# A change to a kernel

A Trainium2 kernel in raw Bass for eight cores. Each change is traced through the code before it is run; then its result is given, and at the end why.

## The inputs

From the reference program:

~~~python
D_MODEL = 2048
BATCH = 1
SEQ = 512
DEPTH = 1
MIX_WIDTH = D_MODEL
GLA_HEADS = 4
GLA_DV = MIX_WIDTH // 2 // GLA_HEADS
GLA_DK = GLA_DV // 2
GLA_RANK = 16
GLA_TAU = 16.0
GLA_CHUNK = 64
ATT_HEADS = 16
ATT_HD = (MIX_WIDTH - GLA_HEADS * GLA_DV) // ATT_HEADS
DILATED_PATTERNS = ((128, 1), (512, 4), (2048, 16))
PEER_NKEYS = 128
PEER_EXPERTS = PEER_NKEYS * PEER_NKEYS
PEER_HEADS = 8
PEER_TOPK = 16
PEER_DQ = 256
PEER_TOKEN_BLOCK = 64
EPS = 1e-6
NEG = -1e30
GLA_QK = GLA_HEADS * GLA_DK
GLA_V = GLA_HEADS * GLA_DV
ATT_W = ATT_HEADS * ATT_HD
IN_SPLITS = (GLA_QK, GLA_QK, GLA_V, GLA_V, GLA_RANK, GLA_RANK, ATT_W, ATT_W, ATT_W)
IN_WIDTH = sum(IN_SPLITS)
kernel_name = "hymba_gla_dilated_peer_encoder"
_drawn_inputs = setup_inputs
def setup_inputs(seed: int = 0) -> dict:
    key = jax.random.key(seed)
    ks = jax.random.split(key, 20)
    nrm = lambda k, shape, scale: jax.random.normal(k, shape, jnp.float32) * scale
    L = DEPTH
    return {
        "x": nrm(ks[0], (BATCH, SEQ, D_MODEL), 1.0),
        "norm1_g": 1.0 + nrm(ks[1], (L, D_MODEL), 0.02),
        "w_in": nrm(ks[2], (L, D_MODEL, IN_WIDTH), D_MODEL ** -0.5),
        "gla_gate_up_f": nrm(ks[3], (L, GLA_RANK, GLA_QK), GLA_RANK ** -0.5),
        "gla_gate_bias_f": nrm(ks[4], (L, GLA_QK), 0.1),
        "gla_gate_up_b": nrm(ks[5], (L, GLA_RANK, GLA_QK), GLA_RANK ** -0.5),
        "gla_gate_bias_b": nrm(ks[6], (L, GLA_QK), 0.1),
        "gla_norm_g": 1.0 + nrm(ks[7], (L, GLA_DV), 0.02),
        "att_norm_g": 1.0 + nrm(ks[8], (L, ATT_W), 0.02),
        "w_out": nrm(ks[9], (L, MIX_WIDTH, D_MODEL), MIX_WIDTH ** -0.5),
        "norm2_g": 1.0 + nrm(ks[10], (L, D_MODEL), 0.02),
        "peer_w_q": nrm(ks[11], (L, D_MODEL, PEER_HEADS * PEER_DQ), D_MODEL ** -0.5),
        "peer_sub_keys": nrm(ks[12], (L, PEER_HEADS, 2, PEER_NKEYS, PEER_DQ // 2), (PEER_DQ // 2) ** -0.5),
        "peer_u": nrm(ks[13], (L, PEER_EXPERTS, D_MODEL), D_MODEL ** -0.5),
        "peer_v": nrm(ks[14], (L, PEER_EXPERTS, D_MODEL), 0.5),
        "final_norm_g": 1.0 + nrm(ks[15], (D_MODEL,), 0.02),
    }
def setup_inputs(seed=0):
    import zlib
    import numpy as np
    out = dict(_drawn_inputs(seed))
    spreads = {}
    factors = {}
    for name, (base, spread) in spreads.items():
        noise = np.random.default_rng([zlib.crc32(name.encode()), seed]).standard_normal(out[name].shape)
        drawn = base * np.exp(spread * noise) if base else spread * noise
        out[name] = __import__('jax').numpy.asarray(drawn.astype(out[name].dtype))
    for name, factor in factors.items():
        out[name] = (out[name] * factor).astype(out[name].dtype)
    return out
~~~

## The kernel

This version passes the check below. Parts that the changes do not touch are left out, as marked.

~~~python
from contextlib import ExitStack
import concourse.bass as bass
import numpy as np
from concourse import mybir
F32 = mybir.dt.float32
F32R = mybir.dt.float32r
U32 = mybir.dt.uint32
ALU = mybir.AluOpType
ACT = mybir.ActivationFunctionType
AX = mybir.AxisListType
CORES = 8
P = 128
# ... lines 13 to 17 left out
D = 2048
KD = D // P
HEADS, DK, DV, RANK = 4, 128, 256, 16
DVT = DV // P
ATT_HEADS, HD = 16, 64
PAIRS = ATT_HEADS // 2
NKEYS, PEER_HEADS, TOPK = 128, 8, 16
# ... lines 25 to 28 left out
LOW = -3.0e38
BLOCK = 512
# ... lines 31 to 38 left out
def places(name):
    return tuple(m for m, n in enumerate(ORDER) if n == name)
M_AV, M_GV = (places("av0"), places("av1")), (places("gv0"), places("gv1"))
M_GATE, M_GK, M_AK, M_AB, M_XT = places("gate")[0], places("gk"), places("ak"), places("ab"), places("xt")
M_GQ, M_GR0, M_GR1, M_AQ0, M_AQ1 = OWN_JOBS = (places("gq"), places("gr0"), places("gr1"), places("aq0"), places("aq1"))
OWN_BANKS = (4, 5, 4, 5, 4)
HEAD_BANKS = (3, 0, 1, 2)
M_OG, M_OA, M_Q = places("og"), places("oa"), places("q")[0]
H_END = M_OA[-1]
SPLIT = sorted([M_GATE, *M_GK, *M_AK, *M_AB, *M_XT, *M_AV[0], *M_AV[1]])
# ... lines 49 to 54 stand in the diff
TURN_Q = (M_Q + LAST,) + tuple(min(M_Q + 4 * b + 4, NTILES - 1) for b in range(1, HEAD_BLOCKS))
KEY_Q = (M_Q + LAST,) + tuple(min(M_Q + 4 * b + 5, NTILES - 1) for b in range(1, HEAD_BLOCKS))
WARM_UP = 26
EARLY_DOTS = 4
EIGHT = TOPK // 2
ROUNDS = HEAD_BLOCKS * TOPK
H_BANKS, ATT_BANKS = (0, 1), (2, 3)
N2_BANKS = (6, 7, 0, 1)
GATHERS = [("u", r) for r in range(TOPK)]
for _r in range(ROUNDS - TOPK):
    GATHERS += [("v", _r), ("u", _r + TOPK)]
GATHERS += [("v", _r) for _r in range(ROUNDS - TOPK, ROUNDS)]
C_IDN, C_FOLD = 0, P
C_N1 = 2 * P
C_N2, C_ATT, C_GLA = C_N1 + KD, C_N1 + 2 * KD, C_N1 + 2 * KD + PAIRS
C_SLOPE = C_GLA + DVT
C_EARLIER, C_LATER = C_SLOPE + PAIRS, C_SLOPE + PAIRS + TT
C_COUNT = C_LATER + TT
C_BACK = C_COUNT + TOPK
NCONST = C_BACK + 2
HALF = T // 2
BLOCK_TOKENS = 2 * OWN
# ... lines 77 to 81 left out
HALF_VALUES = AT * BLOCK
VALUES = HALF_VALUES + 2 * TT * HEADS * OWN
def bank_of(m):
    if m >= M_Q:
        return 2 + (m - M_Q) // 4 % 2
    for job, bank in zip(OWN_JOBS, OWN_BANKS):
        if m in job:
            return bank
    for job, bank in zip(M_GV, (5, 4)):
# ... lines 91 to 102 left out
RING = 9
# ... lines 104 to 111 left out
FREE_AFTER = {RING: M_AB[2], RING + 1: M_AB[2], RING + 2: M_AB[3], RING + 3: M_AB[3], PART_0: M_AB[0], PART_4: M_AB[0],
# ... lines 113 to 120 left out
def all_places():
    free, found = [(-1, p) for p in range(RING)] + [(m, p) for p, m in FREE_AFTER.items()], []
# ... lines 123 to 137 left out
class Chain:
    def __init__(self, eng, sem):
        self.eng, self.sem, self.n = eng, sem, 0
    def __call__(self, ins):
        self.after(self.mark(ins))
    def mark(self, ins):
        self.n += 1
        ins.then_inc(self.sem, 1)
        return self.n
    def after(self, n):
        self.eng.wait_ge(self.sem, n)
def layer(nc, x_t, x_tok, x_own, weights, gate_w, peer_u, peer_v, sub_keys, table, gate_up, gate_mask, gate_add, scan_mask, dist, count,
          gain_f, out):
    with ExitStack() as ctx:
        def sb(name, shape, dt=F32):
            return ctx.enter_context(nc.sbuf_tensor(name, shape, dt))
        def sem(name):
            return ctx.enter_context(nc.semaphore(name))
        psum = ctx.enter_context(nc.psum_tensor("psum", [P, 8, T], F32))
# ... lines 157 to 219 left out
        x_out, gain_f_t, gain_row = work[:, 0:1024], work[:, 1024:2048], work[0:1, 3072:5120]
# ... lines 221 to 227 left out
        tk_in, tk_cut = [tk(n).rearrange("p (c k) -> p c k", c=2) for n in (0, 1)]
        pair_sum, pair_cut = tk(2), tk(3)
        picked = tk(4, 512).rearrange("p (c a b) -> p c a b", a=TOPK, b=TOPK)
        tiny = tk(6).rearrange("p (n k) -> p n k", k=TOPK)
        val, idx, idx_f = tiny[:, 0:2], tiny[:, 2:4].bitcast(U32), tiny[:, 4:6]
        top, place, place_2, place_f = tiny[:, 6], tiny[:, 8].bitcast(U32), tiny[:, 9:11].bitcast(U32), tiny[:, 11:13]
        sel, expert_f = tiny[:, 13:15], tiny[:, 15]
        q_t = tk(7)
        experts = tk(8)[:, 0:ROUNDS].bitcast(U32)
        gates, dots, weight, gelu = [tk(8)[:, 64 * n:64 * n + 64] for n in (1, 2, 3)] + [tk(9)[:, 0:64]]
        top_exp = tk(9)[:, 64:64 + ROUNDS]
        count_up = const[:, C_COUNT:C_COUNT + TOPK]
        small = tk(9)[:, 192:208]
        ss, r2, tk_neg, tk_sum, tk_inv = small[:, 0:2], small[:, 4:5], small[:, 5:6], small[:, 6:7], small[:, 7:8]
        ss_f, r_f, unused_root = small[:, 8:10], small[:, 12:13], small[:, 13:14]
        s_raw = [sem(f"s_raw{n}") for n in range(SLOTS)]
        s_gather = [sem(f"s_gather{n}") for n in range(FIRST_ONCE)]
        s_first_hi, s_first_lo, s_gain_table = sem("s_first_hi"), sem("s_first_lo"), sem("s_gain_table")
        s_w_hi, s_w_lo, s_tile_done = sem("s_w_hi"), sem("s_w_lo"), sem("s_tile_done")
        s_table, s_gate_tables, s_att_tables, s_late_tables = [sem(n) for n in (
            "s_table", "s_gate_tables", "s_att_tables", "s_late_tables")]
        s_ones, s_act_hi, s_act_lo, s_own_x = sem("s_ones"), sem("s_act_hi"), sem("s_act_lo"), sem("s_own_x")
        s_x_square, s_x_added, s_r_sums, s_inverse, s_rms, s_r_twice = [sem(n) for n in (
            "s_x_square", "s_x_added", "s_r_sums", "s_inverse", "s_rms", "s_r_twice")]
        s_vector_step, s_scalar_step, s_pool_step = sem("s_vector_step"), sem("s_scalar_step"), sem("s_pool_step")
        s_rows_taken, s_turned, s_gq, s_gr, s_silu, s_aq_zero, s_aq = [sem(n) for n in (
            "s_rows_taken", "s_turned", "s_gq", "s_gr", "s_silu", "s_aq_zero", "s_aq")]
        s_gate_taken, s_ext, s_z, s_gate_log, s_la, s_cum, s_decay = [sem(n) for n in (
            "s_gate_taken", "s_ext", "s_z", "s_gate_log", "s_la", "s_cum", "s_decay")]
        s_v_rows, s_decayed, s_scores, s_at_copied, s_at_masked = [sem(n) for n in (
            "s_v_rows", "s_decayed", "s_scores", "s_at_copied", "s_at_masked")]
        s_weighed, s_mix, s_mix_hi, s_mix_lo, s_half_mixed, s_mixed = [sem(n) for n in (
            "s_weighed", "s_mix", "s_mix_hi", "s_mix_lo", "s_half_mixed", "s_mixed")]
        s_head_square, s_head_inverse, s_head_rms, s_gla_y = [sem(n) for n in (
            "s_head_square", "s_head_inverse", "s_head_rms", "s_gla_y")]
        s_ak_taken, s_logits, s_biased, s_max, s_probs, s_probs_turned, s_counted, s_prob_sum = [sem(n) for n in (
            "s_ak_taken", "s_logits", "s_biased", "s_max", "s_probs", "s_probs_turned", "s_counted", "s_prob_sum")]
        s_values, s_y_gained, s_y_att = sem("s_values"), sem("s_y_gained"), sem("s_y_att")
        s_att_square, s_att_sum, s_att_inverse, s_att_rms, s_att_out = [sem(n) for n in (
            "s_att_square", "s_att_sum", "s_att_inverse", "s_att_rms", "s_att_out")]
        s_residual, s_h_part, s_h_rows, s_h_turned, s_h_summed, s_h_gain, s_h_square, s_square_folded, s_n2_turned = [sem(n) for n in (
            "s_residual", "s_h_part", "s_h_rows", "s_h_turned", "s_h_summed", "s_h_gain", "s_h_square", "s_square_folded", "s_n2_turned")]
        s_n2_inverse, s_n2_rms, s_n2, s_q_rows, s_q_turned, s_q_t, s_key_scores, s_key_taken = [sem(n) for n in (
            "s_n2_inverse", "s_n2_rms", "s_n2", "s_q_rows", "s_q_turned", "s_q_t", "s_key_scores", "s_key_taken")]
# ... lines 272 to 279 stand in the diff
        def gathered(eng, g):
            n = FIRST_GATHER + g
            eng.wait_ge(s_gather[place_of(n)], 16 * uses(n))
        def buffer(n):
            p = place_of(n)
            if p >= FIRST_PART:
                part = (*PARTS, *ONCE_PARTS)[p - FIRST_PART]
                return late[:, D * part:D * (part + 1)]
            return ring[:, p] if p < RING else ring_more[:, FREED[p - RING]]
        def place_free(eng, n):
# ... lines 290 to 293 left out
            elif last < FIRST_GATHER:
# ... lines 295 to 300 left out
                elif m in SPLIT:
                    eng.wait_ge(s_w_lo, SPLIT.index(m))
                else:
                    eng.wait_ge(s_tile_done, m + 1)
            else:
                what, r = GATHERS[last - FIRST_GATHER]
                eng.wait_ge(s_dot if what == "u" else s_v_round, r + 1)
        @block.sync
        def _(sp):
            for n in range(FIRST_GATHER):
                place_free(sp, n)
# ... lines 312 to 314 left out
                elif m in M_XT:
                    src = x_tok[M_XT.index(m)]
                else:
                    src = gate_w if m == M_GATE else weights[m - sum(t < m for t in (M_GATE, *M_XT))]
# ... lines 319 to 327 stand in the diff
            link = Chain(pool, s_pool_step)
            pool.wait_ge(s_x_square, 2)
            pool.dma_start(up, gate_up).then_inc(s_gate_tables, 16)
# ... lines 331 to 334 left out
            nc.gpsimd.tensor_tensor(own_x[:, :, :], act_hi[:, :, 0:OWN].bitcast(F32), act_lo[:, :, 0:OWN].bitcast(F32), ALU.add).then_inc(s_own_x, 1)
# ... lines 336 to 340 left out
                                                pattern=[[1 - 2 * d, OWN]], channel_multiplier=2 * d - 1).then_inc(s_at_masked, 1)
            pool.wait_ge(s_mix_lo, HEADS)
            pool.dma_start(dist_t, dist).then_inc(s_att_tables, 16)
# ... lines 344 to 356 stand in the diff
            for g, (what, r) in enumerate(GATHERS):
                n = FIRST_GATHER + g
                pool.wait_ge(s_experts, r // EIGHT + 1)
# ... lines 360 to 363 left out
        def _(eng):
            link = Chain(eng, s_scalar_step)
            def split(m):
                n, w = turn_of(m), SPLIT.index(m)
# ... lines 368 to 371 left out
            def root(dst, inverted, count_of, done):
                eng.wait_ge(inverted, count_of)
                nc.scalar.activation(dst, dst, ACT.Sqrt).then_inc(done, 1)
# ... lines 375 to 382 left out
            def value_rows(b):
                eng.wait_ge(s_rms, 1)
                eng.wait_ge(s_tile_done, M_AV[b][-1] + 1)
                for s in range(AT):
                    nc.scalar.activation(vbuf[:, HALF_VALUES * b + BLOCK * s:HALF_VALUES * b + BLOCK * (s + 1)], psum[:, s], ACT.Copy, scale=r_tok[:, s:s + 1]).then_inc(s_v_rows, 1)
# ... lines 388 to 395 left out
            def gate_exps(h):
# ... lines 397 to 406 left out
                nc.scalar.activation(decay[:, n], decay[:, n], ACT.Exp, scale=1.0 / TAU).then_inc(s_decay, 1)
            def copy_at(h):
# ... lines 409 to 413 left out
                for b in range(2):
                    nc.scalar.activation(at[:, b], psum[0:OWN, HEAD_BANKS[h], HALF * b:HALF * b + P].rearrange("p (d q) -> p d q", q=OWN),
                                         ACT.Copy, scale=r_twice[0:OWN, 2 * b:2 * b + 1]).then_inc(s_at_copied, 1)
# ... lines 417 to 424 left out
            def head_rows(b):
                root(g_r[:, b:b + 1], s_head_inverse, b + 1, s_head_rms)
                eng.wait_ge(s_head_rms, b + 1)
                nc.scalar.activation(rows[:, 0:256], psum[:, bank_of(M_GV[b][0]), 0:DV], ACT.Copy, scale=g_r[:, b:b + 1]).then_inc(s_rows_taken, 1)
# ... lines 429 to 431 left out
            def top_exps(b):
                eng.wait_ge(s_top, b + 1)
                nc.scalar.activation(top_exp[:, TOPK * b:TOPK * (b + 1)], top, ACT.Exp, bias=tk_neg, scale=r2, accum_out=tk_sum).then_inc(s_top_exp, 1)
# ... lines 435 to 438 left out
            def features_hi(k):
                nc.scalar.activation(act_hi[:, k], buffer(turn_of_features(k // QUARTER))[:, BLOCK * (k % QUARTER):BLOCK * (k % QUARTER + 1)],
                                     ACT.Copy, scale=const[:, C_N1 + k:C_N1 + k + 1]).then_inc(s_act_hi, 1)
# ... lines 442 to 501 left out
            split(M_AK[0])
            value_rows(1)
            split(M_AK[1])
# ... lines 505 to 507 left out
            split(M_AK[2])
            exps(1)
            split(M_AK[3])
# ... lines 511 to 515 left out
            for a in range(ALONE, PAIRS):
                exps(a)
            root(a_r, s_att_inverse, 1, s_att_rms)
            for i in range(2):
                eng.wait_ge(s_h_rows, i + 1)
                if i:
# ... lines 522 to 529 stand in the diff
                        eng.wait_ge(s_q_turned, b) if b else eng.wait_ge(s_turned, len(OWN_JOBS) + 2)
                        nc.scalar.copy(rows[:, :], psum[:, bank_of(M_Q + 4 * b)]).then_inc(s_q_rows, 1)
                        if 1 <= b < 3:
                            top_exps(b - 1)
                    if m == TURN_Q[b]:
                        eng.wait_ge(s_q_turned, b + 1)
                        if b:
# ... lines 537 to 542 stand in the diff
                            nc.scalar.activation(n2[:, BLOCK * j:BLOCK * (j + 1)], psum[:, N2_BANKS[j]], ACT.Copy, scale=r2).then_inc(s_n2, 1)
            for b in range(HEAD_BLOCKS):
                if b < 2:
                    top_exps(2 + b)
                c = slice(TOPK * b, TOPK * (b + 1))
                eng.wait_ge(s_dot, TOPK * (b + 1))
                nc.scalar.activation(gelu[:, c], dots[:, c], ACT.Gelu).then_inc(s_gelu, 1)
            for i in range(2):
                eng.wait_ge(s_gain_spread, i + 1)
                nc.scalar.copy(gain_f_t[:, BLOCK * i:BLOCK * (i + 1)], psum[:, 2 + i]).then_inc(s_gain_rows, 1)
            eng.wait_ge(s_n2_rms, 1)
            nc.scalar.activation(unused_root, r2, ACT.Sqrt)
            for i in range(2):
                eng.wait_ge(s_v_round, ROUNDS + i)
                if i:
# ... lines 558 to 563 stand in the diff
                return [w[:, SPLIT.index(m) % 2].rearrange("p (k c) -> p k c", c=columns) for w in (w_hi, w_lo)]
            def column_tile(m):
                hi, lo = parts(m, P)
# ... lines 567 to 582 left out
            def four_columns_tile(m, q):
                hi, lo = parts(m, BLOCK)
                for i in range(QUARTER):
                    between(m, i)
                    k = QUARTER * q + i
                    for j in (3, 0, 1, 2):
                        o, c = psum[:, AB_BANKS[j], 0:SEEN], slice(P * j, P * (j + 1))
                        if k == 0:
                            pe.wait_ge((s_biased, s_counted, s_y_att, s_ak_taken)[j], ALONE)
# ... lines 592 to 595 left out
            def row_tile(m, q):
                hi, lo = parts(m, BLOCK)
# ... lines 598 to 657 left out
            def before(m):
# ... lines 659 to 693 left out
                elif m in M_OA:
                    if m == M_OA[0]:
                        pe.wait_ge(s_ak_taken, 2)
                    pe.wait_ge(s_y_gained, M_OA.index(m) + 1)
                elif M_Q <= m < M_Q + QUARTER:
                    pe.wait_ge(s_h_gain, m - M_Q + 1)
                elif m > M_Q + 4 and (m - M_Q) % 4 == 0:
                    pe.wait_ge(s_q_rows, (m - M_Q) // 4 - 1)
            def between(m, k):
# ... lines 703 to 722 left out
                elif m == M_XT[2] and k == 2:
                    turn(3)
                elif m == M_AV[1][1] and k == 1:
# ... lines 726 to 744 stand in the diff
                elif m == M_OG[2]:
                    pair_a(3)
                elif m == M_OA[2]:
                    pair_b(3)
                elif m == M_OG[3]:
                    pair_c(3)
                elif m == M_OA[3]:
                    pair_a(4)
                elif m == M_OG[4]:
                    pair_a(5)
                elif m == M_OG[5]:
                    pair_b(4)
                    pair_a(6)
                elif m == M_OG[6]:
                    pair_c(4)
                    pair_b(5)
                    pair_a(7)
                elif m == M_OG[7]:
                    pair_c(5)
                    pair_b(6)
                elif m == M_OA[4]:
                    pair_c(6)
                    pair_b(7)
                elif m == M_OA[5]:
                    pair_c(7)
                elif m == M_OA[6]:
                    pe.wait_ge(s_att_square, 1)
                    for e in range(2):
                        last = nc.tensor.matmul(psum[OWN * e:OWN * (e + 1), 5, P:P + 1], att_sq, ones[:, 0:1], start=True, stop=True)
                    last.then_inc(s_att_sum, 1)
                elif m == H_END:
                    for i in range(2):
                        turn_h(i)
            def tile(m):
                if m in SPLIT[1:]:
                    pe.wait_ge(s_w_lo, SPLIT.index(m))
# ... lines 781 to 846 left out
            def pair_b(a):
                pe.wait_ge(s_probs, a + 1)
                if a == ALONE:
                    pe.wait_ge(s_ak_taken, ALONE + 2)
# ... lines 851 to 855 left out
            def pair_c(a):
                pe.wait_ge(s_counted, a + 1)
                if a == ALONE:
                    pe.wait_ge(s_ak_taken, ALONE + 3)
# ... lines 860 to 864 left out
                def probs(s, e):
                    return prob_t[a % 2][:, P * s + OWN * e:P * s + OWN * (e + 1)]
                halves = [slice(HD * e, HD * (e + 1)) for e in range(2)]
# ... lines 868 to 875 stand in the diff
                    for s in range(AT):
                        for e, half in enumerate(halves):
                            last = nc.tensor.matmul(psum[half, 5, OWN:2 * OWN], ones[:, 0:HD], probs(s, e), start=(s == 0), stop=(s == AT - 1))
                last.then_inc(s_values, 1)
            def turn_h(i):
                pe.wait_ge(s_h_rows, i + 1)
                for f in range(4):
                    c = BLOCK * i + P * f
                    last = nc.tensor.matmul(psum[:, 6 + i, P * f:P * (f + 1)], h_rows[:, c:c + P], idn, start=True, stop=True)
                last.then_inc(s_h_turned, 1)
            def sum_h(i):
                pe.wait_ge(s_n2, 3 + i)
                nc.tensor.matmul(psum[:, H_BANKS[i]], idn, h_rows[:, BLOCK * i:BLOCK * (i + 1)], start=True, stop=False).then_inc(s_h_summed, 1)
# ... lines 889 to 894 left out
            def across_halves(sums, done):
                for i in range(2):
                    last = nc.tensor.matmul(psum[:, 4, BLOCK - 1:BLOCK], fold, sums[:, i:i + 1], start=(i == 0), stop=(i == 1))
                last.then_inc(done, 1)
# ... lines 899 to 901 left out
            pe.wait_ge(s_ones, 1)
            keep_busy(WARM_UP)
# ... lines 904 to 918 stand in the diff
                        pe.wait_ge(s_q_t, b + 1)
                        pe.wait_ge(s_late_tables, 16)
                        if b:
                            pe.wait_ge(s_key_taken, b)
                        for e in range(2):
                            for c in range(2):
                                to = 256 * (b % 2) + NKEYS * c
                                last = nc.tensor.matmul(psum[OWN * e:OWN * (e + 1), 5, to:to + NKEYS],
# ... lines 927 to 932 stand in the diff
                if m == KEY_Q[1]:
                    for i in range(2):
                        sum_h(i)
            pe.wait_ge(s_gain_f, 16)
            pe.wait_ge(s_q_rows, HEAD_BLOCKS)
            for i in range(2):
                for e in range(2):
                    c = 2 * e + i
                    last = nc.tensor.matmul(psum[OWN * e:OWN * (e + 1), 2 + i], ones[0:1, 0:OWN], gain_row[:, BLOCK * c:BLOCK * (c + 1)], start=True, stop=True)
                last.then_inc(s_gain_spread, 1)
            for g, (what, r) in enumerate(GATHERS):
                if what != "v":
                    continue
                b, k = divmod(r, TOPK)
# ... lines 947 to 950 left out
                for i in range(2):
                    for e in range(2):
                        c = 2 * e + i
                        last = nc.tensor.matmul(psum[OWN * e:OWN * (e + 1), H_BANKS[i]], spread[:, b % 2, k], v_rows[:, BLOCK * c:BLOCK * (c + 1)],
                                                start=False, stop=(r == ROUNDS - 1))
                    if i or r == ROUNDS - 1:
                        last.then_inc(s_v_round, 1)
            pe.wait_ge(s_x2_square, 2)
            across_halves(ss_f, s_x2_folded)
        @block.vector
        def _(dve):
            link = Chain(dve, s_vector_step)
            def rest(m):
                w = SPLIT.index(m)
                dve.wait_ge(s_w_hi, w)
                if m == M_GATE:
                    raw, hi = [v.rearrange("p (k c) -> p k c", c=P) for v in (buffer(turn_of(m)), w_hi[:, w % 2])]
                    for c in (16, 48):
                        last = nc.vector.tensor_tensor(hi[:, :, c:c + 16], raw[:, :, c:c + 16], hi[:, :, c:c + 16].bitcast(F32), ALU.subtract)
                        link.mark(last) if c == 16 else last.then_inc(s_w_lo, 1)
                    return
                nc.vector.tensor_tensor(w_lo[:, w % 2], buffer(turn_of(m)), w_hi[:, w % 2].bitcast(F32), ALU.subtract).then_inc(s_w_lo, 1)
            def inverse(ms, width, dst, done):
                link(nc.vector.tensor_scalar(dst, ms, 1.0 / width, EPS, ALU.mult, ALU.add))
                nc.vector.reciprocal(dst, dst).then_inc(done, 1)
# ... lines 976 to 1028 left out
            def mix_of(h):
                dve.wait_ge(s_at_masked, 4 * (h + 1))
                nc.vector.tensor_tensor(mix[0:OWN, 0:3:2], at[:, :, 0], at[:, :, 1], ALU.add).then_inc(s_mix, 1)
            def mix_low(h):
                dve.wait_ge(s_mix_hi, h + 1)
                c = slice(OWN * h, OWN * (h + 1))
                nc.vector.tensor_tensor(mix_lo[:, :, c], mix, mix_hi[:, :, c].bitcast(F32), ALU.subtract).then_inc(s_mix_lo, 1)
            def own_queries(b):
                dve.wait_ge(s_turned, 4 + b)
                for e in range(2):
                    r = slice(HD * e, HD * (e + 1))
# ... lines 1040 to 1043 left out
            def add_squares(i):
                dve.wait_ge(s_x_square, i + 1)
                link(nc.vector.tensor_tensor(sq[:, 0:2 * T], sq[:, 0:2 * T], sq[:, 2 * T:4 * T], ALU.add))
                if i:
                    link(nc.vector.tensor_tensor(sq_sum, sq_sum, sq[:, 0:T], ALU.add))
                    last = nc.vector.tensor_tensor(sq_sum, sq_sum, sq[:, T:2 * T], ALU.add)
                else:
                    last = nc.vector.tensor_tensor(sq_sum, sq[:, 0:T], sq[:, T:2 * T], ALU.add)
                last.then_inc(s_x_added, 1)
                dve.wait_ge(s_x_added, i + 1)
            def features_lo(k):
                dve.wait_ge(s_act_hi, k + 1)
                nc.vector.scalar_tensor_tensor(
                    out=act_lo[:, k], in0=buffer(turn_of_features(k // QUARTER))[:, BLOCK * (k % QUARTER):BLOCK * (k % QUARTER + 1)],
# ... lines 1058 to 1061 left out
            for i in range(QUARTER):
                dve.wait_ge(s_first_hi, i + 1)
                c = slice(BLOCK * i, BLOCK * (i + 1))
                nc.vector.tensor_tensor(w_lo[:, 0, c], buffer(turn_of(0))[:, c], w_hi[:, 0, c].bitcast(F32), ALU.subtract).then_inc(s_first_lo, 1)
            add_squares(0)
            for i in range(1, XT):
                rest(i)
                for k in range(QUARTER * i, QUARTER * (i + 1)):
                    features_lo(k)
# ... lines 1071 to 1109 stand in the diff
                dve.wait_ge(s_key_scores, b + 1)
# ... lines 1111 to 1133 stand in the diff
                dve.wait_ge(s_top_exp, b + 1)
                link(nc.vector.reciprocal(tk_inv, tk_sum))
                nc.vector.tensor_scalar(gates[:, c16], top_exp[:, c16], tk_inv, None, ALU.mult).then_inc(s_gates, 1)
# ... lines 1137 to 1145 left out
            def mixed_rows(j):
                for i in range(2):
                    dve.wait_ge(s_tile_done, M_XT[j] + 1) if i else dve.wait_ge(s_half_mixed, j + 1)
                    k = QUARTER * j + 2 * i
                    nc.vector.tensor_tensor(mixed(j)[:, BLOCK * i:BLOCK * (i + 1)].rearrange("p (k q) -> p k q", k=2),
                                            psum[:, 6 + i].rearrange("p (k q) -> p k q", k=2),
                                            across(const[:, C_N1 + k:C_N1 + k + 2], 256), ALU.mult).then_inc(s_mixed, 1)
            def head_inverse(b):
                dve.wait_ge(s_head_square, b + 1)
                inverse(g_r[:, b:b + 1], DV, g_r[:, b:b + 1], s_head_inverse)
            def gla_out(b):
                dve.wait_ge(s_turned, len(OWN_JOBS) + b + 1)
                dve.wait_ge(s_silu, 1)
                for t in range(DVT):
# ... lines 1160 to 1163 left out
                    link.mark(last) if t == 0 else last.then_inc(s_gla_y, 1)
            def take_keys(a):
                if a < ALONE:
                    dve.wait_ge(s_tile_done, M_AK[a] + 1)
                    bank = bank_of(M_AK[a])
# ... lines 1169 to 1174 left out
            def bias(a):
# ... lines 1176 to 1180 left out
                nc.vector.scalar_tensor_tensor(out=prob[a % 2], in0=dist_t, scalar=const[:, C_SLOPE + a:C_SLOPE + a + 1], in1=psum[:, 6, 0:SEEN],
                                               op0=ALU.mult, op1=ALU.add).then_inc(s_biased, 1)
                dve.wait_ge(s_biased, a + 1)
                nc.vector.tensor_reduce(negmax[:, a % 2:a % 2 + 1], prob[a % 2], AX.X, ALU.max, negate=True).then_inc(s_max, 1)
            def count_probs(a):
                dve.wait_ge(s_probs_turned, a + 1)
                if a >= 2:
                    dve.wait_ge(s_values, a - 1)
                nc.vector.tensor_tensor(prob_t[a % 2].rearrange("p (s e q) -> p s e q", e=2, q=OWN),
                                        psum[:, 7, 0:SEEN].rearrange("p (s e q) -> p s e q", e=2, q=OWN),
                                        count_t.unsqueeze(2).broadcast_to([P, AT, 2, OWN]), ALU.mult).then_inc(s_counted, 1)
            def values(a):
                dve.wait_ge(s_values, a + 1)
# ... lines 1194 to 1202 left out
                else:
                    link(nc.vector.tensor_tensor(pair_sq, y_att[:, a], y_att[:, a], ALU.mult))
                    last = nc.vector.tensor_tensor(att_sq, att_sq, pair_sq, ALU.add)
                    link(last) if a < PAIRS - 1 else last.then_inc(s_att_square, 1)
# ... lines 1207 to 1225 left out
            nc.vector.tensor_tensor(ext, ext, gadd, ALU.add).then_inc(s_ext, 1)
# ... lines 1227 to 1290 left out
            values(2)
# ... lines 1292 to 1294 left out
            values(3)
# ... lines 1296 to 1298 left out
            for a in range(ALONE, PAIRS):
# ... lines 1300 to 1304 left out
            values(4)
            count_probs(5)
            bias(7)
            values(5)
            count_probs(6)
            values(6)
            count_probs(7)
            values(7)
            dve.wait_ge(s_tile_done, M_OG[-1] + 1)
            dve.wait_ge(s_residual, 16)
            for i in range(2):
                part = x_res[:, BLOCK * i:BLOCK * (i + 1)]
                nc.vector.tensor_tensor(part, psum[:, H_BANKS[i]], part, ALU.add).then_inc(s_h_part, 1)
            dve.wait_ge(s_att_sum, 1)
            inverse(psum[:, 5, P:P + 1], ATT_HEADS * HD, a_r, s_att_inverse)
            dve.wait_ge(s_att_rms, 1)
            dve.wait_ge(s_h_part, 2)
            for i in range(2):
                dve.wait_ge(s_tile_done, H_END + 1) if i else dve.wait_ge(s_att_out, 1)
                c = slice(BLOCK * i, BLOCK * (i + 1))
                nc.vector.scalar_tensor_tensor(out=h_rows[:, c], in0=psum[:, ATT_BANKS[i]], scalar=a_r, in1=x_res[:, c],
                                               op0=ALU.mult, op1=ALU.add).then_inc(s_h_rows, 1)
# ... lines 1327 to 1334 stand in the diff
            for b in range(HEAD_BLOCKS):
                if b == 1:
                    route(3)
                for g, (what, r) in enumerate(GATHERS):
                    if what == "u" and r // TOPK == b:
# ... lines 1340 to 1345 left out
                c16 = slice(TOPK * b, TOPK * (b + 1))
                dve.wait_ge(s_gelu, b + 1)
                dve.wait_ge(s_gates, b + 1)
                link(nc.vector.tensor_tensor(weight[:, c16], gelu[:, c16], gates[:, c16], ALU.mult))
                if b >= 2:
# ... lines 1351 to 1364 stand in the diff
def quarter_tiles(w):
    n = w.shape[1] // BLOCK
    return w.reshape(4, QUARTER, P, n, BLOCK).transpose(3, 0, 2, 1, 4).reshape(n, 4, P, D)
def weight_tiles(a):
# ... lines 1369 to 1372 left out
    tiles = np.empty((NTILES, P, D), np.float32)
    tiles[list(M_GK)] = column_tiles(gk)
    tiles[list(M_AK)] = column_tiles(ak[:, :BLOCK])
    tiles[list(M_AB)] = quarter_tiles(ak[:, BLOCK:])[0]
# ... lines 1377 to 1380 left out
    tiles[[*M_OG, *M_OA]] = a["w_out"][0].reshape(KD, P, D)
    tiles[M_Q:] = quarter_tiles(a["peer_w_q"][0])[:, list(K_ORDER)].reshape(16, P, D)
    return np.ascontiguousarray(tiles[[m for m in range(NTILES) if m not in M_XT and m != M_GATE]])
def core_tables(core, a):
    place, odd = core // 2, core % 2
    time = np.arange(T)[::-1] if odd else np.arange(T)
    start = BLOCK_TOKENS * (TT - 1 - place if odd else place)
    pairs_before, pairs_later = start // 2, (T - BLOCK_TOKENS - start) // 2
    before = start - 2 * np.arange(1, pairs_before + 1)
# ... lines 1390 to 1398 left out
    earlier, after = local < start, local >= start + BLOCK_TOKENS
    mine = ~(earlier | after)
# ... lines 1401 to 1447 left out
        order, earlier, later, back, own = core_tables(c, a)
# ... lines 1449 to 1472 left out
~~~

## The check

Each version is built for the chip and then run in the instruction-level simulator with its race detector on. The run must end, and the outputs must be finite and agree with the reference within bounds. A version can fail by a data race, a semaphore race, a deadlock, NaN or inf, wrong values, a read of memory that it has not written, or a refusal by the build. The simulator fills memory that was never written with NaN and refuses most reads of bytes that still belong to an earlier tile. The race detector takes semaphore waits and drains, with what follows from them, as order. Queue order serves between TensorE's matmuls and transposes, except in the row-tile case below; on another engine it does not order a compute instruction's write after an earlier compute instruction's read, whatever the distance. It also counts as data races, when nothing orders them, two engines on one PSUM bank and 32-partition quadrant, reads included; two matmuls from different row tiles of one tiling mode into one bank and quadrant; and two Pool instructions in which different Q7 cores both read or both write the same 16 partitions, the cores being counted from each operand's start partition. A wait on an engine's compute instruction covers its earlier compute instructions. Most reads of SBUF or PSUM bytes last written under another tensor's name are refused, padding included.

## Change 1, to the kernel above

~~~diff
--- before.py
+++ after.py
@@ -49,6 +49,7 @@
 LOADS = ([("x", 0), ("w", 0)] + [(what, i) for i in range(1, XT) for what in ("w", "x")]
          + [("w", m) for m in range(XT, NTILES)])
 ALONE = len(M_AK)
+POOL_SUMS = (0, 3, 5, 6)
 AB_BANKS = (6, 7, 5, 4)
 HEAD_BLOCKS = PEER_HEADS // 2
 K_ORDER = (0, 2, 1, 3)
@@ -272,8 +273,8 @@
         s_apart, s_top, s_top_exp, s_experts, s_gates = [sem(n) for n in (
             "s_apart", "s_top", "s_top_exp", "s_experts", "s_gates")]
         s_dot, s_gelu, s_spread, s_v_round = [sem(n) for n in ("s_dot", "s_gelu", "s_spread", "s_v_round")]
-        s_x2_square, s_x2_folded, s_f_inverse, s_f_rms, s_final, s_gain_f, s_gain_spread, s_gain_rows, s_out = [sem(n) for n in (
-            "s_x2_square", "s_x2_folded", "s_f_inverse", "s_f_rms", "s_final", "s_gain_f", "s_gain_spread", "s_gain_rows", "s_out")]
+        s_x2_square, s_x2_folded, s_f_inverse, s_f_rms, s_final, s_final_2, s_gained, s_gain_f, s_gain_spread, s_gain_rows, s_out = [sem(n) for n in (
+            "s_x2_square", "s_x2_folded", "s_f_inverse", "s_f_rms", "s_final", "s_final_2", "s_gained", "s_gain_f", "s_gain_spread", "s_gain_rows", "s_out")]
         block = ctx.enter_context(nc.Block())
         def landed(eng, n):
             eng.wait_ge(s_raw[place_of(n)], 16 * uses(n))
@@ -319,9 +320,8 @@
                 sp.dma_start(buffer(n), src).then_inc(s_raw[place_of(n)], 16)
             sp.wait_ge(s_tile_done, NTILES)
             sp.dma_start(gain_row, gain_f).then_inc(s_gain_f, 16)
-            for i in range(2):
-                sp.wait_ge(s_final, i + 1)
-                sp.dma_start(out[:, BLOCK * i:BLOCK * (i + 1)], x_out[:, BLOCK * i:BLOCK * (i + 1)]).then_inc(s_out, 16)
+            sp.wait_ge(s_final, 1)
+            sp.dma_start(out[:, 0:BLOCK], x_out[:, 0:BLOCK]).then_inc(s_out, 16)
             sp.wait_ge(s_out, 32)
         @block.gpsimd
         def _(pool):
@@ -344,13 +344,13 @@
             pool.dma_start(work[:, 2560:2560 + AT * OWN], count).then_inc(s_att_tables, 16)
             pool.wait_ge(s_tile_done, M_GV[1][-1] + 1)
             pool.dma_start(x_res, x_own).then_inc(s_residual, 16)
-            for a in range(PAIRS - 1):
-                if a == ALONE:
+            for n, a in enumerate(POOL_SUMS):
+                if n == 2:
                     pool.wait_ge(s_tile_done, M_AB[2] + 1)
                     pool.dma_start(late[:, 4096:6144], sub_keys).then_inc(s_late_tables, 16)
                 pool.wait_ge(s_counted, a + 1)
-                if a:
-                    pool.wait_ge(s_values, a)
+                if n:
+                    pool.wait_ge(s_values, POOL_SUMS[n - 1] + 1)
                 p = prob_t[a % 2]
                 link(nc.gpsimd.tensor_tensor(prob_sum, p[:, 0:P], p[:, P:2 * P], ALU.add))
                 nc.gpsimd.tensor_tensor(prob_sum, prob_sum, p[:, 2 * P:3 * P], ALU.add).then_inc(s_prob_sum, 1)
@@ -522,8 +522,6 @@
                     eng.wait_ge(s_h_square, i)
                 nc.scalar.activation(junk, h_rows[:, BLOCK * i:BLOCK * (i + 1)], ACT.Square, accum_out=ss[:, i:i + 1]).then_inc(s_h_square, 1)
             for m in range(M_Q, NTILES):
-                if m == M_Q + 1:
-                    root(r2, s_n2_inverse, 1, s_n2_rms)
                 for b in range(HEAD_BLOCKS):
                     if m == M_Q + 4 * b + LAST:
                         eng.wait_ge(s_tile_done, m + 1)
@@ -537,6 +535,7 @@
                             eng.wait_ge(s_key_scores, b)
                         nc.scalar.copy(q_t, psum[:, 4, 0:256]).then_inc(s_q_t, 1)
                     if m == KEY_Q[b] and b == 0:
+                        root(r2, s_n2_inverse, 1, s_n2_rms)
                         eng.wait_ge(s_n2_rms, 1)
                         for j in range(4):
                             eng.wait_ge(s_n2_turned, j + 1)
@@ -558,6 +557,11 @@
                     eng.wait_ge(s_x2_square, i)
                 nc.scalar.activation(junk, psum[:, H_BANKS[i]], ACT.Square, accum_out=ss_f[:, i:i + 1]).then_inc(s_x2_square, 1)
             root(r_f, s_f_inverse, 1, s_f_rms)
+            eng.wait_ge(s_f_rms, 1)
+            eng.wait_ge(s_gained, 2)
+            nc.scalar.activation(x_out[:, BLOCK:2 * BLOCK], x_out[:, BLOCK:2 * BLOCK], ACT.Copy, scale=r_f).then_inc(s_final_2, 1)
+            eng.wait_ge(s_final_2, 1)
+            eng.dma_start(out[:, BLOCK:2 * BLOCK], x_out[:, BLOCK:2 * BLOCK]).then_inc(s_out, 16)
         @block.tensor
         def _(pe):
             def parts(m, columns):
@@ -726,19 +730,19 @@
                     turn(4)
                 elif m == M_AV[1][3] and k == 2:
                     turn_heads(0)
-                elif m == M_AK[1] and k == 5:
+                elif m == M_AK[1] and k == 7:
                     turn_heads(1)
                 for a in range(ALONE - 1):
                     if m == M_AK[a + 1] and k == 2 and a:
                         pair_a(a)
-                    if m == M_AK[a + 1] and k == (7 if a else 3):
+                    if m == M_AK[a + 1] and k == (7 if a else 5):
                         pair_b(a)
-                    if m == M_AK[a + 1] and k == (14 if a else 10):
+                    if m == M_AK[a + 1] and k == (14 if a else 12):
                         pair_c(a)
             def after(m):
                 if m == M_GQ[1]:
                     z(1)
-                elif m == M_AQ0[1]:
+                elif m == M_GR1[3]:
                     scores(3)
                 elif m == M_GV[1][2]:
                     pair_a(0)
@@ -868,8 +872,8 @@
                 for s in range(AT):
                     for e, half in enumerate(halves):
                         nc.tensor.matmul(psum[half, 5, 0:OWN], av[:, a // 4, s, a % 4, half], probs(s, e), start=(s == 0), stop=(s == AT - 1))
-                if a < PAIRS - 1:
-                    pe.wait_ge(s_prob_sum, a + 1)
+                if a in POOL_SUMS:
+                    pe.wait_ge(s_prob_sum, POOL_SUMS.index(a) + 1)
                     for e, half in enumerate(halves):
                         last = nc.tensor.matmul(psum[half, 5, OWN:2 * OWN], ones[:, 0:HD], prob_sum[:, OWN * e:OWN * (e + 1)], start=True, stop=True)
                 else:
@@ -904,15 +908,12 @@
             for m in range(NTILES):
                 tile(m)
                 after(m)
-                if m == M_Q + 1:
-                    pe.wait_ge(s_h_square, 2)
-                    across_halves(ss, s_square_folded)
                 for b in range(HEAD_BLOCKS):
                     if m == TURN_Q[b]:
                         pe.wait_ge(s_q_rows, b + 1)
                         if b:
                             pe.wait_ge(s_q_t, b)
-                        else:
+                        if b == 1:
                             pe.wait_ge(s_n2_inverse, 1)
                         folded(psum[:, 4]).then_inc(s_q_turned, 1)
                     if m == KEY_Q[b]:
@@ -927,6 +928,9 @@
                                                         q_t[:, OWN * (2 * e + c):OWN * (2 * e + c + 1)], keys[:, 2 * (2 * b + e) + c],
                                                         start=True, stop=True)
                         last.then_inc(s_key_scores, 1)
+                        if b == 0:
+                            pe.wait_ge(s_h_square, 2)
+                            across_halves(ss, s_square_folded)
                 if m == KEY_Q[0] + 1:
                     for j in range(4):
                         turn_n2(j)
@@ -1071,39 +1075,40 @@
                 add_squares(i)
             def apart():
                 dve.sem_inc(s_apart, 1)
-            def sixteen(*searches):
+            def best_eight(searches):
                 found = []
                 for values, cut, best, where in searches:
                     apart()
-                    found.append(link.mark(nc.vector.max(best[:, 0:8], values)))
-                removed = []
+                    found.append(link.mark(nc.vector.max(best[:, 0:EIGHT], values)))
                 for (values, cut, best, where), n in zip(searches, found):
                     link.after(n)
                     apart()
-                    removed.append(link.mark(nc.vector.match_replace(cut, best[:, 0:8], values, LOW)))
+                    last = link.mark(nc.vector.max_index(where[:, 0:EIGHT], best[:, 0:EIGHT], values))
+                link.after(last)
+            def next_eight(searches):
+                removed, found = [], []
                 for values, cut, best, where in searches:
                     apart()
-                    link.mark(nc.vector.max_index(where[:, 0:8], best[:, 0:8], values))
-                found = []
+                    removed.append(link.mark(nc.vector.match_replace(cut, best[:, 0:EIGHT], values, LOW)))
                 for (values, cut, best, where), n in zip(searches, removed):
                     link.after(n)
                     apart()
-                    found.append(link.mark(nc.vector.max(best[:, 8:16], cut)))
+                    found.append(link.mark(nc.vector.max(best[:, EIGHT:TOPK], cut)))
                 for (values, cut, best, where), n in zip(searches, found):
                     link.after(n)
                     apart()
-                    last = link.mark(nc.vector.max_index(where[:, 8:16], best[:, 8:16], cut))
+                    last = link.mark(nc.vector.max_index(where[:, EIGHT:TOPK], best[:, EIGHT:TOPK], cut))
                 link.after(last)
             def expert_ids(b, c):
-                c8 = slice(EIGHT * c, EIGHT * (c + 1))
-                link.mark(nc.vector.tensor_single_scalar(place_2[:, 0, c8], place[:, c8], 4, ALU.logical_shift_right))
-                link(nc.vector.tensor_single_scalar(place_2[:, 1, c8], place[:, c8], TOPK - 1, ALU.bitwise_and))
+                c8, n = slice(EIGHT * c, EIGHT * (c + 1)), EIGHT * (c + 1)
+                link.mark(nc.vector.tensor_single_scalar(place_2[:, 0, c8], place[:, c8], 3 + c, ALU.logical_shift_right))
+                link(nc.vector.tensor_single_scalar(place_2[:, 1, c8], place[:, c8], n - 1, ALU.bitwise_and))
                 link(nc.vector.tensor_copy(place_f[:, :, c8], place_2[:, :, c8]))
-                by_place = [P, 2, EIGHT, TOPK]
-                link(nc.vector.tensor_tensor(picked[:, :, c8], place_f[:, :, c8].unsqueeze(3).broadcast_to(by_place),
-                                             count_up.unsqueeze(1).unsqueeze(1).broadcast_to(by_place), ALU.is_equal))
-                link(nc.vector.tensor_tensor(picked[:, :, c8], picked[:, :, c8], idx_f.unsqueeze(2).broadcast_to(by_place), ALU.mult))
-                link(nc.vector.tensor_reduce(sel[:, :, c8], picked[:, :, c8], AX.X, ALU.add))
+                by_place = [P, 2, EIGHT, n]
+                link(nc.vector.tensor_tensor(picked[:, :, c8, 0:n], place_f[:, :, c8].unsqueeze(3).broadcast_to(by_place),
+                                             count_up[:, 0:n].unsqueeze(1).unsqueeze(1).broadcast_to(by_place), ALU.is_equal))
+                link(nc.vector.tensor_tensor(picked[:, :, c8, 0:n], picked[:, :, c8, 0:n], idx_f[:, :, 0:n].unsqueeze(2).broadcast_to(by_place), ALU.mult))
+                link(nc.vector.tensor_reduce(sel[:, :, c8], picked[:, :, c8, 0:n], AX.X, ALU.add))
                 link(nc.vector.scalar_tensor_tensor(out=expert_f[:, c8], in0=sel[:, 0, c8], scalar=float(NKEYS), in1=sel[:, 1, c8], op0=ALU.mult, op1=ALU.add))
                 nc.vector.tensor_copy(experts[:, TOPK * b + EIGHT * c:TOPK * b + EIGHT * (c + 1)], expert_f[:, c8]).then_inc(s_experts, 1)
             def route(b):
@@ -1111,23 +1116,33 @@
                 c16 = slice(TOPK * b, TOPK * (b + 1))
                 nc.vector.tensor_copy(tk_in.rearrange("p c k -> p (c k)"), psum[:, 5, 256 * (b % 2):256 * (b % 2) + 256]).then_inc(s_key_taken, 1)
                 dve.wait_ge(s_key_taken, b + 1)
-                sixteen(*((tk_in[:, c], tk_cut[:, c], val[:, c], idx[:, c]) for c in range(2)))
+                searches = [(tk_in[:, c], tk_cut[:, c], val[:, c], idx[:, c]) for c in range(2)]
+                best_eight(searches)
+                link.mark(nc.vector.tensor_copy(idx_f[:, :, 0:EIGHT], idx[:, :, 0:EIGHT]))
+                few = pair_cut[:, 0:EIGHT * EIGHT]
+                link(nc.vector.tensor_tensor(few.rearrange("p (a b) -> p a b", b=EIGHT), val[:, 0, 0:EIGHT].unsqueeze(2).broadcast_to([P, EIGHT, EIGHT]),
+                                             val[:, 1, 0:EIGHT].unsqueeze(1).broadcast_to([P, EIGHT, EIGHT]), ALU.add))
+                if b:
+                    dve.wait_ge(s_top_exp, b)
+                apart()
+                link(nc.vector.max(top[:, 0:EIGHT], few))
+                apart()
+                link(nc.vector.max_index(place[:, 0:EIGHT], top[:, 0:EIGHT], few))
+                expert_ids(b, 0)
+                if b == 0:
+                    dve.wait_ge(s_square_folded, 1)
+                    inverse(psum[:, 4, BLOCK - 1:BLOCK], D, r2, s_n2_inverse)
+                next_eight(searches)
+                link.mark(nc.vector.tensor_copy(idx_f[:, :, EIGHT:TOPK], idx[:, :, EIGHT:TOPK]))
                 link(nc.vector.tensor_tensor(pair_sum.rearrange("p (a b) -> p a b", b=TOPK), val[:, 0].unsqueeze(2).broadcast_to([P, TOPK, TOPK]),
                                              val[:, 1].unsqueeze(1).broadcast_to([P, TOPK, TOPK]), ALU.add))
-                if b:
-                    dve.wait_ge(s_top_exp, b)
-                link.mark(nc.vector.tensor_copy(idx_f, idx))
-                for c in range(2):
-                    values = pair_cut if c else pair_sum
-                    c8 = slice(EIGHT * c, EIGHT * (c + 1))
-                    if c:
-                        apart()
-                        link(nc.vector.match_replace(pair_cut, top[:, 0:EIGHT], pair_sum, LOW))
-                    apart()
-                    link(nc.vector.max(top[:, c8], values))
-                    apart()
-                    link(nc.vector.max_index(place[:, c8], top[:, c8], values))
-                    expert_ids(b, c)
+                apart()
+                link(nc.vector.match_replace(pair_cut, top[:, 0:EIGHT], pair_sum, LOW))
+                apart()
+                link(nc.vector.max(top[:, EIGHT:TOPK], pair_cut))
+                apart()
+                link(nc.vector.max_index(place[:, EIGHT:TOPK], top[:, EIGHT:TOPK], pair_cut))
+                expert_ids(b, 1)
                 if b == 0:
                     dve.wait_ge(s_n2_rms, 1)
                 nc.vector.tensor_scalar(tk_neg, top[:, 0:1], -1.0, r2, ALU.mult, ALU.mult).then_inc(s_top, 1)
@@ -1327,8 +1342,6 @@
             for i in range(2):
                 for e in range(2):
                     gained_h(i, e)
-            dve.wait_ge(s_square_folded, 1)
-            inverse(psum[:, 4, BLOCK - 1:BLOCK], D, r2, s_n2_inverse)
             for b in range(2):
                 route(b)
             dve.wait_ge(s_n2, 4)
@@ -1351,14 +1364,16 @@
                     dve.wait_ge(s_v_round, TOPK * (b - 1))
                 nc.vector.tensor_tensor(spread[:, b % 2], fold[:, 0:OWN].unsqueeze(1).broadcast_to([P, TOPK, OWN]),
                                         across(weight[:, c16], OWN), ALU.mult).then_inc(s_spread, 1)
+            dve.wait_ge(s_gain_rows, 2)
+            for i in range(2):
+                c = slice(BLOCK * i, BLOCK * (i + 1))
+                dve.wait_ge(s_v_round, ROUNDS + i)
+                nc.vector.tensor_tensor(x_out[:, c], psum[:, H_BANKS[i]], gain_f_t[:, c], ALU.mult).then_inc(s_gained, 1)
             dve.wait_ge(s_x2_folded, 1)
             inverse(psum[:, 4, BLOCK - 1:BLOCK], D, r_f, s_f_inverse)
             dve.wait_ge(s_f_rms, 1)
-            dve.wait_ge(s_gain_rows, 2)
-            for i in range(2):
-                c = slice(BLOCK * i, BLOCK * (i + 1))
-                nc.vector.scalar_tensor_tensor(out=x_out[:, c], in0=psum[:, H_BANKS[i]], scalar=r_f, in1=gain_f_t[:, c],
-                                               op0=ALU.mult, op1=ALU.mult).then_inc(s_final, 1)
+            dve.wait_ge(s_gained, 1)
+            nc.vector.tensor_scalar(x_out[:, 0:BLOCK], x_out[:, 0:BLOCK], r_f, None, ALU.mult).then_inc(s_final, 1)
 def column_tiles(w):
     n = w.shape[1] // P
     return w.reshape(KD, P, n, P).transpose(2, 1, 0, 3).reshape(n, P, D)
~~~

### Trace

1. The hunks, in order.
 - `POOL_SUMS = (0, 3, 5, 6)` is new.
 - Semaphores `s_final_2` and `s_gained` are new.
 - SP stores only columns 0:512 of `x_out`.
 - Pool forms `prob_sum` for four pairs only; the `sub_keys` load moves to n == 2.
 - ScalarE: `root(r2, ...)` moves from M_Q + 1 to KEY_Q[0]. It also gets a final scaling of columns 512:1024 and their store.
 - PE: `turn_heads(1)`, `pair_b(0)`, `pair_c(0)` and `scores(3)` move. `pair_c` tests `a in POOL_SUMS`. `across_halves(ss, ...)` (bank 4, column 511) moves behind the first key scores; the `s_n2_inverse` wait moves to b == 1.
 - VectorE: `sixteen` splits into `best_eight` and `next_eight`; `expert_ids` takes n = 8 or 16; `route` is reordered, with `inverse` inside route(0). The tail multiplies PSUM banks 0 and 1 by the gain before the root is known.

2. Pool sums. For a = 0, 3, 5, 6 Pool waits for `s_counted` a + 1 and, from n = 1, for `s_values` of 1, 4, 6, which follow PE's read of the previous `prob_sum`. PE waits for `s_prob_sum` 1, 2, 3, 4 through `POOL_SUMS.index(a) + 1`. Pairs 1, 2, 4, 7 take the `else` arm, with four accumulating matmuls per half from `probs(s, e)`. Could `prob_t[a % 2]` be overwritten too soon? `count_probs(a)` waits for `s_values` a - 1, the increment of pair a - 2, which comes after both PE's reads and Pool's. Increments and waits agree.

3. The `sub_keys` load keeps `pool.wait_ge(s_tile_done, M_AB[2] + 1)`, and PE waits for `s_late_tables` 16 before the key scores. Its new place, after the sum of pair 3, needs nothing from the keys. No cycle appears.

4. The moved attention calls. `scores(3)` writes bank 2 and its own waits are left out, as are ORDER and the bodies of `turn_heads` and `scores`. The printed lines do not decide these places.

5. Bank 4 around the folded squares. PE at KEY_Q[0] has waited for `s_q_t` 1, so ScalarE's read of `psum[:, 4, 0:256]` is over when `across_halves` writes column 511. VectorE reads that column after `s_square_folded` 1. The next PE write to bank 4 is `folded` at TURN_Q[1], behind `if b == 1: pe.wait_ge(s_n2_inverse, 1)`. Tiles in between use banks 2 and 3, and `turn_n2` uses N2_BANKS 6, 7, 0, 1. Bank 4 stays ordered.

6. Does the moved root make a cycle? ScalarE at KEY_Q[0] issues the q_t copy first, then waits for `s_n2_inverse`. VectorE in route(0) needs `s_key_scores` 1, which needs that copy; it then reaches `inverse` with no ScalarE wait on the way, since `if b:` skips `s_top_exp`. PE increments `s_square_folded` after `s_h_square` 2, which ScalarE gave earlier. VectorE later waits for `s_n2_rms`, which the root gives. `top_exps(0)` sits in ScalarE's b = 1 turn, after the rows copy that PE needs. All of these waits can be met.

7. The search. `few` is the 8 × 8 sum of the best eight of each side. A pair (i, j) among the eight largest needs (i + 1)(j + 1) ≤ 8, so both indices are below 8. Shift 3 and mask 7 fit width 8; shift 4 and mask 15 fit width 16 for c = 1. `match_replace(pair_cut, top[:, 0:EIGHT], pair_sum, LOW)` removes values made by the same fp32 adds. The result is unchanged.

8. Order inside the search. `best_eight` waits for each max before its `max_index` and for the last of them. The `idx_f` copy is marked and covered by the `link` on `few`. `few` lies in `pair_cut`, whose readers are linked before `match_replace` rewrites it. `top` keeps `dve.wait_ge(s_top_exp, b)` before its first write. `idx_f[:, :, 0:n]` is read only where it has been written: eight columns for c = 0, sixteen for c = 1.

9. The output half on ScalarE. It waits for `s_f_rms` 1 and `s_gained` 2, scales in place, waits for `s_final_2` 1 and stores. VectorE touches only columns 0:512 after that. `s_out` collects 16 from each of two stores, and SP waits for the full 32. This half is ordered.

10. The gained products. VectorE now runs, for each i, `dve.wait_ge(s_v_round, ROUNDS + i)` and then reads `psum[:, H_BANKS[i]]`. PE's increments: rounds 0 to 62 give 63; round 63 gives 64 after bank 0's matmuls and 65 after bank 1's. So VectorE reads bank 0 at 64 and bank 1 at 65.

11. Who else reads those banks then? ScalarE runs `eng.wait_ge(s_v_round, ROUNDS + i)` and `nc.scalar.activation(junk, psum[:, H_BANKS[i]], ACT.Square, ...)`. It uses the same thresholds, the same banks 0 and 1, and all 128 partitions. Is one placed after the other? VectorE's other wait is `s_gain_rows` 2, from ScalarE copies issued before the squares. ScalarE's other wait there is `s_x2_square` 1, its own. `s_gained` is waited for only after the squares and the root, and VectorE waits for `s_x2_folded` only after both products. No line orders the first product against the first square, nor the second product against the second square.

12. In the old tail the products followed `s_x2_folded` 1, which PE gave after `s_x2_square` 2. That chain separated the reads, and the move has dropped it. The Trainium skill's PSUM page counts ScalarE-read against VectorE-read on one bank and quadrant as a collision, and the check counts reads too. Both engines are released by the same increment, so they would also meet in time.

13. Weighing. The search, the bank 4 column and the wait graph hold as far as they are printed. The tail has an unordered pair of reads of bank 0, then of bank 1, on every schedule. No earlier fault follows from the printed lines; the moved `scores(3)` stays undecided. The forecast is a PSUM bank conflict between VectorE's gain product and ScalarE's square, reported as a data race.

Verdict before the run: it fails with a data race (chance of passing: 4 in 100).

### Result

The version failed with a data race.

~~~text
PsumBankConflict: PSUM bank conflict (core 0): Activation READ(psum) and the earlier DVE READ(psum) both use PSUM bank 0, partitions 0-31, and nothing orders them: the earlier instruction is DVE instruction #511 and engine Activation is only synchronized with DVE instructions through #510.
Prior Instruction I-4553 : DVE TensorTensor wait:S[s_v_round]>=64 out=[dt.float32@work_set:[[6656, 128], [1, 512]]] in=[dt.float32@psum_set:[[4096, 128], [1, 512]], dt.float32@work_set+1024:[[6656, 128], [1, 512]]] op=AluOpType.mult  update:S[s_gained]++1
Current Instruction I-1252 : ACT Activation wait:S[s_v_round]>=64 out=[dt.float32@work_set+5504:[[6656, 128], [1, 512]], dt.float32@vbuf_set+3528:[[3584, 128], [1, 1]]] in=[dt.float32@psum_set:[[4096, 128], [1, 512]], 0, 1, 0] func=ActivationFunctionType.Square  update:S[s_x2_square]++1
~~~

## Trying a fix

Steps 10 to 12 found this: DVE #511, at s_v_round 64, is the first gain product on bank 0, and the Activation read is the first square, ordered only through #510. Each product must wait for s_x2_square i + 1, which also mends bank 1.

~~~diff
--- before.py
+++ after.py
@@ -1368,5 +1368,5 @@
             for i in range(2):
                 c = slice(BLOCK * i, BLOCK * (i + 1))
-                dve.wait_ge(s_v_round, ROUNDS + i)
+                dve.wait_ge(s_x2_square, i + 1)
                 nc.vector.tensor_tensor(x_out[:, c], psum[:, H_BANKS[i]], gain_f_t[:, c], ALU.mult).then_inc(s_gained, 1)
             dve.wait_ge(s_x2_folded, 1)
~~~

ScalarE squares bank i behind s_v_round ROUNDS + i, so s_x2_square i + 1 places each product after both the matmuls and the square. The second square waits for the first, so the two increments are ordered. No cycle appears: the squares wait for nothing from the products. The remaining risk is a fault in the scaled halves or their stores, or wrong values that the race hid; both looked sound in the trace. Chance of passing: 91 in 100.

The patched version passed the check.

The run confirms the one-wait patch, on a simulator and not on a chip. It cures the fault. Given up is the overlap of a product with its own bank's square; the first product may still run beside the second square. "Each product must wait for s_x2_square i + 1" is too strong: squares that wait for `s_gained` i + 1 would also be ordered. "Both looked sound in the trace": step 9 found only ScalarE's half ordered.

## Why change 1 failed

The deciding rule, in the check's statement and in the Trainium skill's page "PSUM — Partial Sum Buffer", is that two engines may not access one bank and 32-partition quadrant with nothing to order them, reads included.

In the kernel before change 1 the products stood behind `dve.wait_ge(s_x2_folded, 1)`, which PE gave only after both squares.

On a chip, the skill page measured ScalarE-read against VectorE-read as raising `PSUM_COLLISION` with wrong data. Two reads released together would very likely meet; this kernel on a chip is not run.

The trace in hindsight. The forecast was right. Step 11 decided it, with step 10's counts and step 12's lost chain; the message shows the first of the two pairs, and the bank 1 pair was not reached. Step 2 has one false number, which the verdict does not rest on. It gives the `else` arm four accumulating matmuls per half, but the arm runs `range(AT)`. The line of `AT` is not printed. Pool's two adds, however, sum three blocks of P columns (`p[:, 0:P]`, `p[:, P:2 * P]`, `p[:, 2 * P:3 * P]`), and both arms must give the same sum, so there are three. The step's semaphore counts stand. Step 4 rested on left-out lines (ORDER, `turn_heads`, `scores`) and said so. The patched version, which differs only in the one wait, passed with the moved attention calls, the Pool sums, the bank 4 column and the search in place, which settles those doubts in the simulator for the whole, though no run tested one of those hunks alone.

To carry over. When a PSUM access is moved earlier, past a wait that came through another engine's work, list the other engines' accesses to the same bank and 32-partition quadrant that the dropped wait kept apart from it, and find for each the wait that still orders the pair, reads against reads included.
